# A change to a kernel

A Trainium2 kernel in Tile. Each change is traced through the code before it is run; then its result is given, and at the end why.

## The reference

~~~python
import jax, jax.numpy as jnp
from jax import lax
import numpy as np
D_MODEL = 2048
BATCH = 1
SEQ = 256
DEPTH = 1
MIX_WIDTH = D_MODEL
CHUNK = 128
SGU_HEADS = 8
SGU_WIDTH = MIX_WIDTH // 2
SGU_HEAD_DIM = SGU_WIDTH // SGU_HEADS
RET_HEADS = 8
RET_WIDTH = MIX_WIDTH - SGU_WIDTH
RET_HEAD_DIM = RET_WIDTH // RET_HEADS
IN_WIDTH = 2 * SGU_WIDTH + 4 * RET_WIDTH
D_FF = ((8 * D_MODEL // 3 + 255) // 256) * 256
ROPE_BASE = 10000.0
EPS = 1e-6
kernel_name = "hybrid_sgu_retention_block"
def _rms(x, g):
    xf = x.astype(jnp.float32)
    y = xf * lax.rsqrt(jnp.mean(xf * xf, axis=-1, keepdims=True) + EPS)
    return (y * g.astype(jnp.float32)).astype(x.dtype)
def _rotary(x, pos):
    half = x.shape[-1] // 2
    inv = 1.0 / (ROPE_BASE ** (jnp.arange(half, dtype=jnp.float32) / half))
    ang = pos.astype(jnp.float32)[:, None] * inv[None, :]
    cos = jnp.cos(ang)[None, :, None, :]
    sin = jnp.sin(ang)[None, :, None, :]
    x1, x2 = x[..., :half], x[..., half:]
    return jnp.concatenate([x1 * cos - x2 * sin, x1 * sin + x2 * cos], axis=-1)
def _spatial_gate(u, v, ln_g, ln_b, w_s, b_s):
    B, S, _ = u.shape
    nc = S // CHUNK
    u = u.reshape(B, nc, CHUNK, SGU_HEADS, SGU_HEAD_DIM).astype(jnp.float32)
    v = v.reshape(B, nc, CHUNK, SGU_HEADS, SGU_HEAD_DIM).astype(jnp.float32)
    mu = jnp.mean(v, axis=-1, keepdims=True)
    var = jnp.mean(jnp.square(v - mu), axis=-1, keepdims=True)
    vn = (v - mu) * lax.rsqrt(var + EPS) * ln_g.astype(jnp.float32) + ln_b.astype(jnp.float32)
    causal = jnp.tril(jnp.ones((CHUNK, CHUNK), dtype=jnp.float32))
    ws = w_s.astype(jnp.float32) * causal[None]
    mixed = jnp.einsum('hts,bnshd->bnthd', ws, vn) + b_s.astype(jnp.float32).T[:, :, None]
    return (u * mixed).reshape(B, S, SGU_WIDTH)
def _retention(q, k, v, g, gn_g, gn_b, pos):
    B, S, _ = q.shape
    nc = S // CHUNK
    H, Dk = RET_HEADS, RET_HEAD_DIM
    q = _rotary(q.astype(jnp.float32).reshape(B, S, H, Dk), pos)
    k = _rotary(k.astype(jnp.float32).reshape(B, S, H, Dk), pos) * (Dk ** -0.5)
    q = q.reshape(B, nc, CHUNK, H, Dk)
    k = k.reshape(B, nc, CHUNK, H, Dk)
    v = v.astype(jnp.float32).reshape(B, nc, CHUNK, H, Dk)
    log_gamma = jnp.log(1.0 - jnp.exp2(-5.0 - jnp.arange(H, dtype=jnp.float32)))
    idx = jnp.arange(CHUNK, dtype=jnp.float32)
    diff = idx[:, None] - idx[None, :]
    decay = jnp.where(diff[None] >= 0,
                      jnp.exp(jnp.maximum(diff, 0.0)[None] * log_gamma[:, None, None]), 0.0)
    zeta = jnp.exp((CHUNK - 1.0 - idx)[None, :] * log_gamma[:, None])
    xi = jnp.exp((idx + 1.0)[None, :] * log_gamma[:, None])
    gamma_c = jnp.exp(CHUNK * log_gamma)
    scores = jnp.einsum('bnihd,bnjhd->bnhij', q, k) * decay[None, None]
    intra = jnp.einsum('bnhij,bnjhe->bnihe', scores, v)
    kv_chunk = jnp.einsum('bnjhd,bnjhe,hj->nbhde', k, v, zeta)
    def step(R, kv):
        return gamma_c[None, :, None, None] * R + kv, R
    _, R_prev = lax.scan(step, jnp.zeros((B, H, Dk, Dk), jnp.float32), kv_chunk)
    inter = jnp.einsum('bnihd,nbhde,hi->bnihe', q, R_prev, xi)
    o = intra + inter
    mu = jnp.mean(o, axis=-1, keepdims=True)
    var = jnp.mean(jnp.square(o - mu), axis=-1, keepdims=True)
    o = (o - mu) * lax.rsqrt(var + EPS) * gn_g.astype(jnp.float32) + gn_b.astype(jnp.float32)
    o = o.reshape(B, S, RET_WIDTH)
    return jax.nn.silu(g.astype(jnp.float32)) * o
def setup_inputs(seed: int = 0) -> dict:
    key = jax.random.key(seed)
    ks = jax.random.split(key, 18)
    f = jnp.float32
    n = lambda k, shape, s: jax.random.normal(k, shape, f) * s
    return {
        "x": jax.random.normal(ks[0], (BATCH, SEQ, D_MODEL), f),
        "norm1_g": 1.0 + n(ks[1], (DEPTH, D_MODEL), 0.02),
        "w_in": n(ks[2], (DEPTH, D_MODEL, IN_WIDTH), D_MODEL ** -0.5),
        "sgu_ln_g": 1.0 + n(ks[3], (DEPTH, SGU_HEADS, SGU_HEAD_DIM), 0.02),
        "sgu_ln_b": n(ks[4], (DEPTH, SGU_HEADS, SGU_HEAD_DIM), 0.02),
        "w_spatial": n(ks[5], (DEPTH, SGU_HEADS, CHUNK, CHUNK), CHUNK ** -0.5),
        "b_spatial": 1.0 + n(ks[6], (DEPTH, SGU_HEADS, CHUNK), 0.02),
        "ret_gn_g": 1.0 + n(ks[7], (DEPTH, RET_HEADS, RET_HEAD_DIM), 0.02),
        "ret_gn_b": n(ks[8], (DEPTH, RET_HEADS, RET_HEAD_DIM), 0.02),
        "w_out": n(ks[9], (DEPTH, MIX_WIDTH, D_MODEL), MIX_WIDTH ** -0.5),
        "norm2_g": 1.0 + n(ks[10], (DEPTH, D_MODEL), 0.02),
        "w_gate": n(ks[11], (DEPTH, D_MODEL, D_FF), D_MODEL ** -0.5),
        "w_up": n(ks[12], (DEPTH, D_MODEL, D_FF), D_MODEL ** -0.5),
        "w_down": n(ks[13], (DEPTH, D_FF, D_MODEL), D_FF ** -0.5),
        "final_norm_g": 1.0 + n(ks[14], (D_MODEL,), 0.02),
    }
def reference(x, norm1_g, w_in, sgu_ln_g, sgu_ln_b, w_spatial, b_spatial, ret_gn_g, ret_gn_b,
              w_out, norm2_g, w_gate, w_up, w_down, final_norm_g):
    S = x.shape[1]
    pos = jnp.arange(S, dtype=jnp.int32)
    splits = [SGU_WIDTH, 2 * SGU_WIDTH, 2 * SGU_WIDTH + RET_WIDTH,
              2 * SGU_WIDTH + 2 * RET_WIDTH, 2 * SGU_WIDTH + 3 * RET_WIDTH]
    for l in range(DEPTH):
        h = _rms(x, norm1_g[l])
        proj = jnp.einsum('bsd,de->bse', h, w_in[l])
        u, v_s, q, k, v_r, g = jnp.split(proj, splits, axis=-1)
        y_sgu = _spatial_gate(u, v_s, sgu_ln_g[l], sgu_ln_b[l], w_spatial[l], b_spatial[l])
        y_ret = _retention(q, k, v_r, g, ret_gn_g[l], ret_gn_b[l], pos)
        mixed = jnp.concatenate([y_sgu, y_ret], axis=-1).astype(x.dtype)
        x = x + jnp.einsum('bse,ed->bsd', mixed, w_out[l])
        h2 = _rms(x, norm2_g[l])
        a = jax.nn.silu(jnp.einsum('bsd,df->bsf', h2, w_gate[l])) * jnp.einsum('bsd,df->bsf', h2, w_up[l])
        x = x + jnp.einsum('bsf,fd->bsd', a, w_down[l])
    return _rms(x, final_norm_g)
_first_inputs = setup_inputs
def setup_inputs(seed=0):
    import zlib
    import numpy as np
    out = dict(_first_inputs(seed))
    spreads = {}
    factors = {'sgu_ln_g': 7.903,
     'sgu_ln_b': 7.821,
     'b_spatial': 5.05,
     'ret_gn_g': 8.0,
     'ret_gn_b': 8.0,
     'norm2_g': 5.061,
     'final_norm_g': 2.783}
    for name, (base, spread) in spreads.items():
        noise = np.random.default_rng([zlib.crc32(name.encode()), seed]).standard_normal(out[name].shape)
        drawn = base * np.exp(spread * noise) if base else spread * noise
        out[name] = __import__('jax').numpy.asarray(drawn.astype(out[name].dtype))
    for name, factor in factors.items():
        out[name] = (out[name] * factor).astype(out[name].dtype)
    return out
_narrow_inputs = setup_inputs
def setup_inputs(seed=0):
    out = dict(_narrow_inputs(seed))
    wider = {'sgu_ln_g': 4.13,
     'sgu_ln_b': 4.11,
     'b_spatial': 3.97,
     'ret_gn_g': 4.27,
     'ret_gn_b': 4.52,
     'final_norm_g': 3.13}
    for name, times in wider.items():
        mean = out[name].mean()
        out[name] = (mean + times * (out[name] - mean)).astype(out[name].dtype)
    return out
_drawn_inputs = setup_inputs
def setup_inputs(seed=0):
    import zlib
    import numpy as np
    out = dict(_drawn_inputs(seed))
    spreads = {}
    factors = {}
    for name, (base, spread) in spreads.items():
        noise = np.random.default_rng([zlib.crc32(name.encode()), seed]).standard_normal(out[name].shape)
        drawn = base * np.exp(spread * noise) if base else spread * noise
        out[name] = __import__('jax').numpy.asarray(drawn.astype(out[name].dtype))
    for name, factor in factors.items():
        out[name] = (out[name] * factor).astype(out[name].dtype)
    return out
~~~

## The kernel

This version passes the check below.

~~~python
import itertools
from contextlib import ExitStack
import concourse.bass as bass
import concourse.tile as tile
from concourse import mybir
from concourse._compat import with_exitstack
F32 = mybir.dt.float32
F32R = mybir.dt.float32r
I32 = mybir.dt.int32
AF = mybir.ActivationFunctionType
ALU = mybir.AluOpType
PSUM = bass.MemoryType.PSUM
P = 128
S = 256
NT = S // P
D = 2048
KD = D // P
H = 8
SGU = 1024
DFF = 5632
KF = DFF // P
NC = 512
HC = NC // P
NF = DFF // NC
EPS = 1e-6
PAD_BIG = 480
PAD_BASE = 40
SEVEN_GU = (1, 3, 5)
WARM = 10
@with_exitstack
def block_kernel(ctx: ExitStack, tc: tile.TileContext, a: dict, out: bass.AP):
    nc = tc.nc
    big = ctx.enter_context(tc.tile_pool(name="big", bufs=1))
    wp = ctx.enter_context(tc.tile_pool(name="wp", bufs=3))
    base = ctx.enter_context(tc.tile_pool(name="base", bufs=1))
    acc = ctx.enter_context(tc.tile_pool(name="acc", bufs=4, space=PSUM))
    sm = ctx.enter_context(tc.tile_pool(name="sm", bufs=4, space=PSUM))
    def mm(o, l, r, start, stop):
        nc.tensor.matmul(o, lhsT=l, rhs=r, start=start, stop=stop)
    def split(src, cols, step):
        parts = []
        for c in range(0, cols, step):
            hi = wp.tile([P, step], F32R, name="hi", bufs=4, padded_shape=[P, 1024])
            lo = wp.tile([P, step], F32R, name="lo", bufs=4, padded_shape=[P, 1024])
            nc.scalar.copy(hi, src[:, c:c + step])
            nc.vector.tensor_tensor(out=lo, in0=src[:, c:c + step], in1=hi.bitcast(F32), op=ALU.subtract)
            parts.append((hi, lo))
        return parts
    def load_piece(src, step=1024):
        raw = wp.tile([P, 2048], F32, name="raw", bufs=3)
        nc.sync.dma_start(raw, src)
        return split(raw, 2048, step)
    def rsqrt(v, n, pool):
        t = pool.tile([P, n], I32, name="rs_t", bufs=2, padded_shape=[P, 8])
        y = pool.tile([P, n], I32, name="rs_y", bufs=2, padded_shape=[P, 8])
        w = pool.tile([P, n], F32, name="rs_w", bufs=2, padded_shape=[P, 8])
        nc.vector.tensor_single_scalar(t, v.bitcast(I32), 1, op=ALU.logical_shift_right)
        nc.vector.tensor_scalar(out=y, in0=t, scalar1=-1.0, scalar2=float(0x5F3759DF), op0=ALU.mult, op1=ALU.add)
        yf = y.bitcast(F32)
        for i in range(3):
            r = pool.tile([P, n], F32, name="rs_r", bufs=6, padded_shape=[P, 8])
            nc.vector.tensor_tensor(out=w, in0=yf, in1=yf, op=ALU.mult)
            nc.vector.scalar_tensor_tensor(out=w, in0=w, scalar=-0.5, in1=v, op0=ALU.mult, op1=ALU.mult)
            nc.vector.scalar_tensor_tensor(out=r, in0=w, scalar=1.5, in1=yf, op0=ALU.add, op1=ALU.mult)
            yf = r
        return yf
    def row_rstd(parts, pool):
        n = parts.shape[1]
        v = pool.tile([P, 1], F32, name="rs_v", bufs=2)
        nc.vector.tensor_reduce(out=v, in_=parts[:, 0:n - 1], op=ALU.add, axis=mybir.AxisListType.X)
        nc.vector.tensor_scalar(out=v, in0=v, scalar1=1.0 / D, scalar2=EPS, op0=ALU.mult, op1=ALU.add)
        w = pool.tile([P, 1], F32, name="rs_u", bufs=2)
        nc.vector.tensor_scalar(
            out=w, in0=parts[:, n - 1:n], scalar1=1.0 / D, scalar2=v, op0=ALU.mult, op1=ALU.add)
        return rsqrt(w, 1, pool)
    big.tile([P, PAD_BIG], F32, name="pad_big")
    base.tile([P, PAD_BASE], F32, name="pad_base")
    x_sb = [big.tile([P, D], F32, name=f"x{n}") for n in range(NT)]
    hT = [big.tile([P, 4, 2 * S], F32R, name=f"hT{i}") for i in range(4)]
    mT = [big.tile([P, 4, 2 * S], F32R, name=f"mT{i}") for i in range(4)]
    head = base.tile([P, 2 * KD + 2 * S], F32, name="head")
    cols = head[:, 0:2 * KD]
    ident = base.tile([P, P], F32, name="ident")
    ones = base.tile([P, P], F32, name="ones")
    sq1 = base.tile([P, NT, 4], F32, name="sq1")
    sq2 = base.tile([P, NT, 4], F32, name="sq2")
    sq3 = base.tile([P, NT, 4], F32, name="sq3")
    def gemm_tok(lT, pieces, order, todo=(), apart=0):
        ps = [acc.tile([P, NC], F32, name="acc") for _ in range(NT)]
        todo = dict(todo)
        k_first, k_last = 4 * order[0], 4 * order[-1] + 3
        def row_tile(n, ks):
            for k, wh, wl in ks:
                ah = lT[k // 4][:, k % 4, n * P:(n + 1) * P]
                al = lT[k // 4][:, k % 4, S + n * P:S + (n + 1) * P]
                mm(ps[n], ah, wh, k == k_first, False)
                mm(ps[n], ah, wl, False, False)
                mm(ps[n], al, wh, False, k == k_last)
        kept = []
        for i, g in enumerate(order):
            for f in todo.get(i, ()):
                f()
            parts = pieces(g)
            per = 4 // len(parts)
            ks = [
                (4 * g + per * j + q, hi[:, q * NC:(q + 1) * NC], lo[:, q * NC:(q + 1) * NC])
                for j, (hi, lo) in enumerate(parts) for q in range(per)
            ]
            if i < len(order) - apart:
                for k in ks:
                    for n in range(NT):
                        row_tile(n, [k])
            else:
                kept += ks
        if kept:
            for n in range(NT):
                row_tile(n, kept)
        return ps
    p1 = ExitStack()
    mix = p1.enter_context(tc.tile_pool(name="mix", bufs=1))
    nc.vector.memset(ones, 1.0)
    for _ in range(WARM):
        ps = sm.tile([P, NC], F32, name="sm")
        mm(ps[:, 0:P], ones, ones, True, True)
    warm = mix.tile([P, 1], F32, name="warm")
    nc.scalar.activation(warm, ones[:, 0:1], AF.Silu)
    def work():
        return mix.tile([P, NC], F32, name="work", bufs=22)
    def const8():
        return mix.tile([P, H, P], F32, name="const8", bufs=2)
    first = []
    for g in range(4):
        raw = wp.tile([P, 2048], F32, name="raw", bufs=3)
        xt = [work() for _ in range(2)]
        for j in range(2):
            if g == 0 and j == 0:
                nc.sync.dma_start(head, a["head"])
                xt[0] = head[:, 2 * KD:2 * KD + 2 * S]
            else:
                nc.sync.dma_start(xt[j], a["xT"][2 * g + j])
            if g == 0:
                for c in range(2 * j, 2 * j + 2):
                    nc.sync.dma_start(raw[:, c * NC:(c + 1) * NC], a["w_in"][0, g][:, c * NC:(c + 1) * NC])
        if g > 0:
            nc.sync.dma_start(raw, a["w_in"][0, g])
        if g == 0:
            first += split(raw[:, 0:NC], NC, NC)
        for q in range(4):
            k = 4 * g + q
            src = xt[q // 2][:, q % 2 * S:(q % 2 + 1) * S]
            nc.scalar.activation(hT[g][:, q, 0:S], src, AF.Copy, scale=cols[:, k:k + 1])
            nc.vector.scalar_tensor_tensor(
                out=hT[g][:, q, S:2 * S], in0=src, scalar=cols[:, k:k + 1],
                in1=hT[g][:, q, 0:S].bitcast(F32), op0=ALU.mult, op1=ALU.subtract)
            if g == 0 and q < 3:
                first += split(raw[:, (q + 1) * NC:(q + 2) * NC], NC, NC)
        if g > 0:
            first.append(split(raw, 2048, NC if g == 1 else 1024))
    first = [first[0:4]] + first[4:]
    csn = mix.tile([P, NT, 2, 64], F32, name="csn")
    wsT, xi = const8(), const8()
    tril = mix.tile([P, P], F32, name="tril")
    vecs = mix.tile([P, 2 * H], F32, name="vecs")
    bs, zeta = vecs[:, 0:H], vecs[:, H:2 * H]
    gains = {}
    def load_x():
        for n in range(NT):
            nc.sync.dma_start(x_sb[n], a["x"][n * P:(n + 1) * P])
        nc.sync.dma_start(csn, a["csn"])
    def load_gains(i):
        gains[i] = mix.tile([P, 2, SGU], F32, name="gains")
        nc.sync.dma_start(gains[i], a["gains"][2 * i:2 * i + 2].partition_broadcast(P))
    def load_sgu():
        nc.sync.dma_start(wsT, a["wsT"])
        nc.sync.dma_start(tril, a["tril"])
        nc.sync.dma_start(vecs, a["vecs"])
        nc.gpsimd.tensor_tensor(out=wsT, in0=wsT, in1=tril.unsqueeze(1).broadcast_to([P, H, P]), op=ALU.mult)
    def load_xi():
        nc.sync.dma_start(ident, a["ident"])
        nc.sync.dma_start(xi, a["xi"].partition_broadcast(P))
    def load_decay():
        st["decay"] = const8()
        nc.sync.dma_start(st["decay"], a["decay"])
    def sumsq(src, dst):
        junk = wp.tile([P, NC], mybir.dt.bfloat16, name="junk", bufs=1)
        nc.scalar.activation(junk, src, AF.Square, accum_out=dst)
    rstd1, cosr, sinr, nsinr = [], [], [], []
    def stats1():
        for n in range(NT):
            for c in range(4):
                sumsq(x_sb[n][:, c * NC:(c + 1) * NC], sq1[:, n, c:c + 1])
            r = base.tile([P, 1], F32, name=f"rstd1_{n}")
            nc.vector.tensor_copy(r, row_rstd(sq1[:, n, :], base))
            rstd1.append(r)
            for lst, src, f in ((cosr, csn[:, n, 0, :], 1.0), (sinr, csn[:, n, 1, :], 1.0), (nsinr, csn[:, n, 1, :], -1.0)):
                t = mix.tile([P, 64], F32, name=f"rot{len(cosr)}{len(sinr)}{len(nsinr)}")
                nc.vector.tensor_scalar(out=t, in0=src, scalar1=r, scalar2=f, op0=ALU.mult, op1=ALU.mult)
                lst.append(t)
    def w_in_pieces(c):
        if c == 0:
            return lambda g: first[g]
        return lambda g: load_piece(a["w_in"][c, g])
    def heads(t):
        return t.rearrange("p (h d) -> p h d", h=HC)
    def norm_heads(src, dst, gi, half):
        st = mix.tile([P, HC, 6], F32, name="st", bufs=2)
        mv = mix.tile([P, HC, 2], F32, name="mv", bufs=2)
        v = mix.tile([P, HC], F32, name="var", bufs=2)
        for h in range(HC):
            nc.vector.bn_stats(out=st[:, h, :], in_=src[:, h * P:(h + 1) * P])
        for h in range(HC):
            nc.vector.bn_aggr(out=mv[:, h, :], in_=st[:, h, :])
        nc.vector.tensor_scalar(out=v, in0=mv[:, :, 1], scalar1=EPS, scalar2=None, op0=ALU.add)
        r = rsqrt(v, HC, mix)
        for h in range(HC):
            nc.vector.tensor_scalar(
                out=dst[:, h * P:(h + 1) * P], in0=src[:, h * P:(h + 1) * P],
                scalar1=mv[:, h, 0:1], scalar2=r[:, h:h + 1], op0=ALU.subtract, op1=ALU.mult)
        cs = slice(half * NC, (half + 1) * NC)
        nc.gpsimd.tensor_tensor(out=dst, in0=dst, in1=gains[gi][:, 0, cs], op=ALU.mult)
        nc.gpsimd.tensor_tensor(out=dst, in0=dst, in1=gains[gi][:, 1, cs], op=ALU.add)
    st = {}
    def scaled(ps, n):
        t = work()
        nc.scalar.activation(t, ps, AF.Copy, scale=rstd1[n])
        return t
    def evac_vs(half, ps):
        for n in range(NT):
            st["vs", half, n] = scaled(ps[n], n)
    def norm_vs(half):
        for n in range(NT):
            t = st["vs", half, n]
            norm_heads(t, t, 0, half)
    def evac_rot(key, half, ps):
        for n in range(NT):
            t = work()
            u = work()
            shape = [P, HC, 2, 64]
            p4, t4, u4 = (z.rearrange("p (h e d) -> p h e d", h=HC, e=2) for z in (ps[n], t, u))
            nc.vector.tensor_tensor(
                out=t4, in0=p4, in1=cosr[n].unsqueeze(1).unsqueeze(1).broadcast_to(shape), op=ALU.mult)
            half_shape = [P, HC, 64]
            nc.vector.tensor_tensor(
                out=u4[:, :, 0, :], in0=p4[:, :, 1, :], in1=nsinr[n].unsqueeze(1).broadcast_to(half_shape), op=ALU.mult)
            nc.vector.tensor_tensor(
                out=u4[:, :, 1, :], in0=p4[:, :, 0, :], in1=sinr[n].unsqueeze(1).broadcast_to(half_shape), op=ALU.mult)
            nc.gpsimd.tensor_tensor(out=t, in0=t, in1=u, op=ALU.add)
            st[key, half, n] = t
    def evac_vr(half, ps):
        for n in range(NT):
            t = scaled(ps[n], n)
            st["vr", half, n] = t
        z = work()
        nc.gpsimd.tensor_tensor(
            out=heads(z), in0=heads(st["vr", half, 0]),
            in1=zeta[:, half * HC:(half + 1) * HC].unsqueeze(2).broadcast_to([P, HC, P]), op=ALU.mult)
        st["vz", half] = z
    def evac_g(half, ps):
        for n in range(NT):
            t = work()
            nc.scalar.activation(t, ps[n], AF.Silu, scale=rstd1[n])
            nc.vector.tensor_tensor(out=t, in0=t, in1=st["on", half, n], op=ALU.mult)
            st["y", H // HC + half, n] = t
    def evac_u(half, ps):
        for n in range(NT):
            t = work()
            nc.vector.scalar_tensor_tensor(
                out=t, in0=ps[n], scalar=rstd1[n], in1=st["mb", half, n], op0=ALU.mult, op1=ALU.mult)
            st["y", half, n] = t
    def sgu(half):
        for n in range(NT):
            ps = sm.tile([P, NC], F32, name="sm")
            v = st["vs", half, n]
            for h in range(HC):
                mm(ps[:, h * P:(h + 1) * P], wsT[:, half * HC + h, :], v[:, h * P:(h + 1) * P], True, True)
            t = work()
            nc.vector.tensor_tensor(
                out=heads(t), in0=heads(ps),
                in1=bs[:, half * HC:(half + 1) * HC].unsqueeze(2).broadcast_to([P, HC, P]), op=ALU.add)
            st["mb", half, n] = t
    def turn(key, half):
        for n in range(NT):
            ps = sm.tile([P, NC], F32, name="sm")
            src = st[key, half, n]
            for h in range(HC):
                nc.tensor.transpose(ps[:, h * P:(h + 1) * P], src[:, h * P:(h + 1) * P], ident)
            t = work()
            nc.scalar.copy(t, ps)
            st[key + "T", half, n] = t
            if key == "q" and n == 1:
                t = work()
                nc.vector.tensor_tensor(
                    out=heads(t), in0=heads(ps), in1=xi[:, half * HC:(half + 1) * HC, :], op=ALU.mult)
                st["qx", half] = t
    def scores(half):
        for n in range(NT):
            ps = sm.tile([P, NC], F32, name="sm")
            q, k = st["qT", half, n], st["kT", half, n]
            for h in range(HC):
                hs = slice(h * P, (h + 1) * P)
                mm(ps[:, hs], k[:, hs], q[:, hs], True, True)
            t = work()
            nc.vector.tensor_tensor(
                out=heads(t), in0=heads(ps), in1=st["decay"][:, half * HC:(half + 1) * HC, :], op=ALU.mult)
            st["sc", half, n] = t
        ps = sm.tile([P, NC], F32, name="sm")
        for h in range(HC):
            hs = slice(h * P, (h + 1) * P)
            mm(ps[:, hs], st["k", half, 0][:, hs], st["vz", half][:, hs], True, True)
        t = work()
        nc.scalar.copy(t, ps)
        st["kv", half] = t
    def attend(half):
        for n in range(NT):
            ps = sm.tile([P, NC], F32, name="sm")
            for h in range(HC):
                hs = slice(h * P, (h + 1) * P)
                mm(ps[:, hs], st["sc", half, n][:, hs], st["vr", half, n][:, hs], True, n == 0)
                if n == 1:
                    mm(ps[:, hs], st["qx", half][:, hs], st["kv", half][:, hs], False, True)
            t = work()
            norm_heads(ps, t, 1, half)
            st["on", half, n] = t
    def turn_y(quarter):
        for n in range(NT):
            ps = sm.tile([P, NC], F32, name="sm")
            src = st["y", quarter, n]
            for h in range(HC):
                nc.tensor.transpose(ps[:, h * P:(h + 1) * P], src[:, h * P:(h + 1) * P], ident)
            hi = mT[quarter][:, :, n * P:(n + 1) * P]
            lo = mT[quarter][:, :, S + n * P:S + (n + 1) * P]
            nc.scalar.copy(hi, heads(ps))
            nc.vector.tensor_tensor(out=lo, in0=heads(ps), in1=hi.bitcast(F32), op=ALU.subtract)
    plan = [
        (lambda ps: evac_vs(0, ps), {}),
        (lambda ps: evac_vs(1, ps), {2: [load_x], 3: [stats1]}),
        (lambda ps: evac_rot("q", 0, ps), {1: [lambda: load_gains(0), lambda: norm_vs(0)], 2: [load_sgu], 3: [load_xi]}),
        (lambda ps: evac_rot("k", 0, ps), {0: [lambda: norm_vs(1)], 1: [lambda: sgu(0)], 2: [lambda: turn("q", 0)]}),
        (lambda ps: evac_vr(0, ps), {0: [lambda: sgu(1)], 1: [load_decay], 2: [lambda: turn("k", 0)], 3: [lambda: load_gains(1)]}),
        (lambda ps: evac_rot("q", 1, ps), {2: [lambda: scores(0)]}),
        (lambda ps: evac_rot("k", 1, ps), {2: [lambda: attend(0), lambda: turn("q", 1)]}),
        (lambda ps: evac_vr(1, ps), {2: [lambda: turn("k", 1)]}),
        (lambda ps: evac_g(0, ps), {2: [lambda: scores(1)]}),
        (lambda ps: evac_g(1, ps), {2: [lambda: attend(1), lambda: turn_y(2)]}),
        (lambda ps: evac_u(0, ps), {2: [lambda: turn_y(3)]}),
        (lambda ps: evac_u(1, ps), {2: [lambda: turn_y(0)]}),
    ]
    waiting = None
    for i, (evac, todo) in enumerate(plan):
        if i == 1:
            todo[3].append(waiting)
        ps = gemm_tok(hT, w_in_pieces(i), range(4), todo)
        if i == 0:
            waiting = lambda ps=ps, evac=evac: evac(ps)
        else:
            evac(ps)
    h2 = hT
    def residual1(c, n, ps, sq):
        xs = x_sb[n][:, c * NC:(c + 1) * NC]
        nc.vector.tensor_tensor(out=xs, in0=ps, in1=xs, op=ALU.add)
        sumsq(xs, sq[:, n, c:c + 1])
    def residual(c, ps, sq):
        for n in range(NT):
            residual1(c, n, ps[n], sq)
    def sums_of(x11, x12, x21, x22, dst):
        t = ff.tile([P, 4, P], F32, name="sums", bufs=1)
        nc.vector.tensor_tensor(out=t[:, 0, :], in0=x21, in1=x22, op=ALU.add)
        nc.vector.tensor_tensor(out=t[:, 1, :], in0=x21, in1=x11, op=ALU.subtract)
        nc.vector.tensor_tensor(out=t[:, 2, :], in0=t[:, 0, :], in1=x11, op=ALU.subtract)
        nc.vector.tensor_tensor(out=t[:, 3, :], in0=x12, in1=t[:, 2, :], op=ALU.subtract)
        nc.scalar.copy(dst[:, 0, :, :], t)
        nc.vector.tensor_tensor(out=dst[:, 1, :, :], in0=t, in1=dst[:, 0, :, :].bitcast(F32), op=ALU.subtract)
    def turn_x(c):
        for half in range(2):
            ps = sm.tile([P, NC], F32, name="sm")
            for j in range(2):
                k = 4 * c + 2 * half + j
                for n in range(NT):
                    nc.tensor.transpose(
                        ps[:, j * S + n * P:j * S + (n + 1) * P], x_sb[n][:, k * P:(k + 1) * P], ident)
            for j in range(2):
                k = 4 * c + 2 * half + j
                g2 = cols[:, KD + k:KD + k + 1]
                src = ps[:, j * S:(j + 1) * S]
                nc.scalar.activation(h2[c][:, 2 * half + j, 0:S], src, AF.Copy, scale=g2)
                nc.vector.scalar_tensor_tensor(
                    out=h2[c][:, 2 * half + j, S:2 * S], in0=src, scalar=g2,
                    in1=h2[c][:, 2 * half + j, 0:S].bitcast(F32), op0=ALU.mult, op1=ALU.subtract)
            p = 2 * c + half
            if p in SEVEN_GU:
                hf = ff.tile([P, 2, S], F32, name="hf", bufs=1)
                for j in range(2):
                    g2 = cols[:, KD + 2 * p + j:KD + 2 * p + j + 1]
                    nc.scalar.activation(hf[:, j, :], ps[:, j * S:(j + 1) * S], AF.Copy, scale=g2)
                sums_of(hf[:, 0, 0:P], hf[:, 1, 0:P], hf[:, 0, P:], hf[:, 1, P:], h2s[p])
    for c in range(4):
        todo = {3: [lambda: turn_y(1)]} if c == 0 else {2: [lambda: turn_x(c - 1)]}
        ps = gemm_tok(mT, lambda g: load_piece(a["w_out"][c, g]), [2, 3, 0, 1], todo)
        residual(c, ps, sq2)
        if c == 0:
            p1.close()
            ff = ctx.enter_context(tc.tile_pool(name="ff", bufs=1))
            h2s = {p: ff.tile([P, 2, 4, P], F32R, name=f"h2s{p}") for p in SEVEN_GU}
    af = [ff.tile([P, 4, S], F32, name=f"af{j}") for j in range(NF)]
    rstd2 = []
    def pair_classic(src):
        return load_piece(src)
    odd = itertools.count()
    def pair_seven(src):
        raw = wp.tile([P, 2048], F32, name="raw", bufs=3)
        nc.sync.dma_start(raw, src)
        b12, b22, b21 = raw[:, 0:NC], raw[:, 2 * NC:3 * NC], raw[:, 3 * NC:]
        t = big.tile([P, 4 * NC], F32, name=f"mT{next(odd) % 2}")
        t13, t24 = t[:, 0:2 * NC], t[:, 2 * NC:]
        (plain,) = split(raw[:, NC:3 * NC], 2 * NC, 2 * NC)
        nc.vector.tensor_tensor(
            out=t13.rearrange("p (b c) -> p b c", b=2), in0=b12.unsqueeze(1).broadcast_to([P, 2, NC]),
            in1=raw[:, NC:3 * NC].rearrange("p (b c) -> p b c", b=2), op=ALU.subtract)
        nc.vector.tensor_tensor(out=t24[:, 0:NC], in0=b22, in1=t13[:, 0:NC], op=ALU.subtract)
        nc.vector.tensor_tensor(out=t24[:, NC:], in0=b21, in1=t24[:, 0:NC], op=ALU.subtract)
        (one,) = split(t13, 2 * NC, 2 * NC)
        (last,) = split(b21, NC, NC)
        (two,) = split(t24, 2 * NC, 2 * NC)
        cut = lambda part, h: tuple(x[:, h * NC:(h + 1) * NC] for x in part)
        return {1: cut(plain, 0), 3: cut(plain, 1), 5: cut(one, 0), 7: cut(one, 1),
                6: cut(two, 0), 4: cut(two, 1), 2: cut(last, 0)}
    def three(bank, left, right, start, stop):
        (lh, ll), (rh, rl) = left, right
        mm(bank, lh, rh, start, False)
        mm(bank, lh, rl, False, False)
        mm(bank, ll, rh, False, stop)
    odd_quad = itertools.count()
    def quad(src, order, seven, left, forms, todo=(), apart=0):
        todo = dict(todo)
        bank = {k: acc.tile([P, NC], F32, name="acc") for k in ("11", "12", "21", "22")}
        begun, mixed = set(), {}
        last7 = max([i for i, p in enumerate(order) if p in seven], default=-1)
        classic_left = [p for p in order if p not in seven]
        if seven:
            for k in (1, 5, 7, 6):
                bank[k] = sm.tile([P, NC], F32, name="sm")
        where = {1: 1, 2: "11", 3: "12", 4: "21", 5: 5, 6: 6, 7: 7}
        def go(b, l, r, stop):
            three(bank[b], l, r, b not in begun, stop)
            begun.add(b)
        kept = []
        for i, p in enumerate(order):
            for f in todo.get(i, ()):
                f()
            if p in seven:
                right = pair_seven(src(p))
                for k in (1, 3, 5, 7, 2, 6, 4) if i else (1, 5, 7, 6, 3, 2, 4):
                    whole = i == len(order) - 1 if isinstance(where[k], str) else i == last7
                    go(where[k], forms(p, k), right[k], whole)
                if i == last7:
                    t = big.tile([P, 4, NC], F32, name=f"mT{2 + next(odd_quad) % 2}")
                    t1, v, w, z = (t[:, i, :] for i in range(4))
                    nc.scalar.copy(t1, bank[1])
                    nc.vector.tensor_tensor(out=v, in0=bank[6], in1=t1, op=ALU.add)
                    nc.vector.tensor_tensor(out=w, in0=bank[5], in1=v, op=ALU.add)
                    nc.vector.tensor_tensor(out=z, in0=bank[7], in1=w, op=ALU.add)
                    nc.vector.tensor_tensor(out=v, in0=bank[7], in1=v, op=ALU.add)
                    mixed = {"11": t1, "12": w, "21": v, "22": z}
                continue
            (h0, l0), (h1, l1) = pair_classic(src(p))
            cut = lambda h, l, c: (h[:, c * NC:(c + 1) * NC], l[:, c * NC:(c + 1) * NC])
            right = {"12": cut(h0, l0, 0), "11": cut(h0, l0, 1), "22": cut(h1, l1, 0), "21": cut(h1, l1, 1)}
            todo_rows = [(p, right, i == len(order) - 1)]
            if i >= len(order) - apart:
                kept += todo_rows
                if i < len(order) - 1:
                    continue
                todo_rows, kept = kept, []
            for r in "12":
                for p_, right_, end in todo_rows:
                    for m in "12":
                        for c in "12":
                            go(r + c, left(p_, r + m), right_[m + c], end and m == "2")
        return bank, mixed
    def left_of(hi_lo):
        def left(p, rm):
            r, m = int(rm[0]) - 1, int(rm[1]) - 1
            return hi_lo(2 * p + m, r)
        return left
    def h2_at(k, r):
        h = h2[k // 4][:, k % 4, :]
        return h[:, r * P:(r + 1) * P], h[:, S + r * P:S + (r + 1) * P]
    h2_left = left_of(h2_at)
    def h2_forms(p, k):
        if k in (1, 2, 4):
            return h2_left(p, {1: "11", 2: "12", 4: "22"}[k])
        j = {5: 0, 7: 1, 6: 2, 3: 3}[k]
        return h2s[p][:, 0, j, :], h2s[p][:, 1, j, :]
    def finish_up(j, bank, mixed):
        rows = []
        for r in range(NT):
            g, u = bank[f"{r + 1}1"], bank[f"{r + 1}2"]
            if mixed:
                gs, us = mixed[f"{r + 1}1"], mixed[f"{r + 1}2"]
                nc.vector.tensor_tensor(out=gs, in0=g, in1=gs, op=ALU.add)
                nc.vector.tensor_tensor(out=us, in0=u, in1=us, op=ALU.add)
                g, u = gs, us
            sg = ff.tile([P, NC], F32, name="sg", bufs=2)
            t = u if mixed else ff.tile([P, NC], F32, name="ar", bufs=4)
            nc.scalar.activation(sg, g, AF.Silu, scale=rstd2[r])
            nc.vector.scalar_tensor_tensor(out=t, in0=u, scalar=rstd2[r], in1=sg, op0=ALU.mult, op1=ALU.mult)
            rows.append(t)
        return rows
    def turn_a(j, rows):
        for half in range(2):
            ps = sm.tile([P, NC], F32, name="sm")
            for q in range(2):
                f = 2 * half + q
                for n in range(NT):
                    nc.tensor.transpose(ps[:, q * S + n * P:q * S + (n + 1) * P], rows[n][:, f * P:(f + 1) * P], ident)
            nc.scalar.copy(af[j][:, 2 * half:2 * half + 2, :], ps.rearrange("p (q t) -> p q t", q=2))
    def norm2():
        for n in range(NT):
            r = base.tile([P, 1], F32, name=f"rstd2_{n}")
            nc.vector.tensor_copy(r, row_rstd(sq2[:, n, :], base))
            rstd2.append(r)
    waiting = None
    for j in range(NF):
        todo = {}
        if j == 0:
            todo[5] = [lambda: turn_x(3), norm2]
        else:
            todo[6] = [waiting]
        bank, mixed = quad(lambda p: a["w_gu"][j, p], range(KD // 2), SEVEN_GU, h2_left, h2_forms, todo)
        rows = finish_up(j, bank, mixed)
        waiting = lambda j=j, rows=rows: turn_a(j, rows)
    gf = big.tile([P, D], F32, name="hT3")
    nc.gpsimd.dma_start(gf, a["gf"].partition_broadcast(P))
    def a_split():
        made = {}
        def at(k, r):
            j = k // 4
            if j not in made:
                h = big.tile([P, 2, 4, S], F32R, name=f"hT{next(odd) % 3}")
                hi, lo = h[:, 0], h[:, 1]
                nc.scalar.copy(hi, af[j])
                nc.vector.tensor_tensor(out=lo, in0=af[j], in1=hi.bitcast(F32), op=ALU.subtract)
                made[j] = hi, lo
            return tuple(x[:, k % 4, r * P:(r + 1) * P] for x in made[j])
        return left_of(at)
    for c in range(2):
        todo = {6: [waiting]} if c == 0 else {}
        bank, _ = quad(lambda p: a["w_down"][c, p], range(KF // 2), (), a_split(), None, todo, 2 if c else 0)
        for n in range(NT):
            for m in range(2):
                residual1(2 * c + m, n, bank[f"{n + 1}{m + 1}"], sq3)
        if c == 0:
            for m in range(2):
                for n in range(NT):
                    xs = x_sb[n][:, m * NC:(m + 1) * NC]
                    nc.gpsimd.tensor_tensor(out=xs, in0=xs, in1=gf[:, m * NC:(m + 1) * NC], op=ALU.mult)
    for n in range(NT):
        r = row_rstd(sq3[:, n, :], base)
        for c in (0, 2, 1, 3):
            xs = x_sb[n][:, c * NC:(c + 1) * NC]
            if c >= 2:
                nc.vector.scalar_tensor_tensor(
                    out=xs, in0=xs, scalar=r, in1=gf[:, c * NC:(c + 1) * NC], op0=ALU.mult, op1=ALU.mult)
            elif c == 0:
                nc.scalar.activation(xs, xs, AF.Copy, scale=r)
            else:
                nc.scalar.activation(xs, xs, AF.Copy, scale=r)
            nc.sync.dma_start(out[n * P:(n + 1) * P, c * NC:(c + 1) * NC], xs)
_PLAN = [2, 3, 4, 6, 8, 5, 7, 9, 10, 11, 0, 1]
def _chunks(w, order=None):
    k, n = w.shape
    w = w.reshape(k // 512, 4, P, n // NC, NC)
    if order is not None:
        w = w[:, :, :, order]
    return w.transpose(3, 0, 2, 1, 4).reshape(n // NC, k // 512, P, 4 * NC)
def _pairs(w1, w2):
    import numpy as np
    k, n = w1.shape
    w = np.stack([np.asarray(v).reshape(k // 256, 2, P, n // NC, NC) for v in (w2, w1)])
    return w.transpose(4, 1, 3, 2, 0, 5).reshape(n // NC, k // 256, P, 4 * NC)
def _constants():
    import numpy as np
    f = np.float32
    half = P // 2
    e = (np.arange(half, dtype=f) / f(half)).astype(np.float64)
    inv = (f(1) / np.power(10000.0, e).astype(f)).astype(f)
    ang = np.arange(S, dtype=f)[:, None] * inv[None, :]
    csn = np.stack([np.cos(ang), np.sin(ang)], axis=1).astype(f)
    csn = csn.reshape(NT, P, 2, half).transpose(1, 0, 2, 3)
    lg = np.log1p(-np.exp2(-5.0 - np.arange(H)))
    idx = np.arange(P, dtype=np.float64)
    diff = idx[None, :] - idx[:, None]
    scale = P ** -0.5
    decay = np.where(diff[:, None, :] >= 0, np.exp(np.maximum(diff, 0)[:, None, :] * lg[None, :, None]), 0.0) * scale
    zeta = np.exp((P - 1.0 - idx)[:, None] * lg[None, :]) * scale
    xi = np.exp((idx + 1.0)[None, :] * lg[:, None])
    return {
        "csn": csn,
        "decay": decay.astype(f),
        "zeta": zeta.astype(f),
        "xi": xi.astype(f),
        "tril": (diff >= 0).astype(f),
        "ident": np.eye(P, dtype=f),
    }
def kernel(x, norm1_g, w_in, sgu_ln_g, sgu_ln_b, w_spatial, b_spatial, ret_gn_g, ret_gn_b,
           w_out, norm2_g, w_gate, w_up, w_down, final_norm_g):
    import numpy as np
    import concourse.bacc as bacc
    from concourse.bass_utils import run_bass_kernel_spmd
    c = _constants()
    x2 = np.asarray(x)[0]
    xT = x2.T.reshape(KD // 2, 2, P, S).transpose(0, 2, 1, 3).reshape(KD // 2, P, 2 * S)
    def col(v):
        return np.asarray(v).reshape(KD, P).T
    arrays = {
        "x": x2,
        "xT": xT,
        "head": np.concatenate([col(norm1_g[0]), col(norm2_g[0]), xT[0]], axis=1),
        "w_in": _chunks(np.asarray(w_in)[0], _PLAN),
        "w_out": _chunks(np.asarray(w_out)[0]),
        "w_gu": _pairs(np.asarray(w_gate)[0], np.asarray(w_up)[0]),
        "w_down": _pairs(*(np.asarray(w_down)[0].reshape(DFF, 2, 2, NC)[:, :, i].reshape(DFF, D // 2) for i in range(2))),
        "wsT": np.asarray(w_spatial)[0].transpose(2, 0, 1),
        "vecs": np.concatenate([np.asarray(b_spatial)[0].T, c["zeta"]], axis=1),
        "gains": np.stack([np.asarray(v)[0].reshape(SGU) for v in (sgu_ln_g, sgu_ln_b, ret_gn_g, ret_gn_b)]),
        "gf": np.asarray(final_norm_g),
        "csn": c["csn"],
        "decay": c["decay"],
        "xi": c["xi"],
        "tril": c["tril"],
        "ident": c["ident"],
    }
    nc = bacc.Bacc("TRN2", target_bir_lowering=False, num_devices=1)
    feeds, args = {}, {}
    for name, v in arrays.items():
        v = np.ascontiguousarray(v)
        feeds[f"in_{name}"] = v
        args[name] = nc.dram_tensor(f"in_{name}", v.shape, mybir.dt.from_np(v.dtype), kind="ExternalInput").ap()
    out = nc.dram_tensor("out_0", (S, D), F32, kind="ExternalOutput").ap()
    with tile.TileContext(nc) as tc:
        block_kernel(tc, args, out)
    r = run_bass_kernel_spmd(nc, [feeds], core_ids=[0])
    return r.results[0]["out_0"].reshape(1, S, D)
~~~

## The check

Each version is built for the chip and then run in the instruction-level simulator with its race detector on. The run must end, and the outputs must be finite and agree with the reference within bounds. A version can fail by a data race, a semaphore race, a deadlock, NaN or inf, wrong values, a read of memory that it has not written, or a refusal by the build. The simulator fills memory that was never written with NaN and refuses most reads of bytes that still belong to an earlier tile. Tile gives a tile its slot at its first write; tiles of one tag take their slots in the order in which the code first writes them, while other ready work may be reordered; a deadlock over slots is found when the kernel is built.

## Change 1, to the kernel above

~~~diff
--- before.py
+++ after.py
@@ -50,20 +50,25 @@
         raw = wp.tile([P, 2048], F32, name="raw", bufs=3)
         nc.sync.dma_start(raw, src)
         return split(raw, 2048, step)
-    def rsqrt(v, n, pool):
-        t = pool.tile([P, n], I32, name="rs_t", bufs=2, padded_shape=[P, 8])
-        y = pool.tile([P, n], I32, name="rs_y", bufs=2, padded_shape=[P, 8])
-        w = pool.tile([P, n], F32, name="rs_w", bufs=2, padded_shape=[P, 8])
+    def rsqrt(v, shape, pool, name):
+        t = pool.tile([P] + shape, I32, name=name + "t", bufs=2)
+        g = pool.tile([P] + shape, I32, name=name + "g", bufs=2)
         nc.vector.tensor_single_scalar(t, v.bitcast(I32), 1, op=ALU.logical_shift_right)
-        nc.vector.tensor_scalar(out=y, in0=t, scalar1=-1.0, scalar2=float(0x5F3759DF), op0=ALU.mult, op1=ALU.add)
-        yf = y.bitcast(F32)
+        nc.vector.tensor_scalar(out=g, in0=t, scalar1=-1.0, scalar2=float(0x5F3759DF), op0=ALU.mult, op1=ALU.add)
+        y = g.bitcast(F32)
         for i in range(3):
-            r = pool.tile([P, n], F32, name="rs_r", bufs=6, padded_shape=[P, 8])
-            nc.vector.tensor_tensor(out=w, in0=yf, in1=yf, op=ALU.mult)
-            nc.vector.scalar_tensor_tensor(out=w, in0=w, scalar=-0.5, in1=v, op0=ALU.mult, op1=ALU.mult)
-            nc.vector.scalar_tensor_tensor(out=r, in0=w, scalar=1.5, in1=yf, op0=ALU.add, op1=ALU.mult)
-            yf = r
-        return yf
+            w = pool.tile([P] + shape, F32, name=name + "w", bufs=2)
+            r = pool.tile([P] + shape, F32, name=name + "r", bufs=6)
+            if shape == [1]:
+                nc.vector.tensor_scalar(out=w, in0=y, scalar1=y, scalar2=v, op0=ALU.mult, op1=ALU.mult)
+                nc.vector.tensor_scalar(out=w, in0=w, scalar1=-0.5, scalar2=1.5, op0=ALU.mult, op1=ALU.add)
+                nc.vector.tensor_tensor(out=r, in0=w, in1=y, op=ALU.mult)
+            else:
+                nc.vector.tensor_tensor(out=w, in0=y, in1=y, op=ALU.mult)
+                nc.vector.scalar_tensor_tensor(out=w, in0=w, scalar=-0.5, in1=v, op0=ALU.mult, op1=ALU.mult)
+                nc.vector.scalar_tensor_tensor(out=r, in0=w, scalar=1.5, in1=y, op0=ALU.add, op1=ALU.mult)
+            y = r
+        return y
     def row_rstd(parts, pool):
         n = parts.shape[1]
         v = pool.tile([P, 1], F32, name="rs_v", bufs=2)
@@ -72,7 +77,7 @@
         w = pool.tile([P, 1], F32, name="rs_u", bufs=2)
         nc.vector.tensor_scalar(
             out=w, in0=parts[:, n - 1:n], scalar1=1.0 / D, scalar2=v, op0=ALU.mult, op1=ALU.add)
-        return rsqrt(w, 1, pool)
+        return rsqrt(w, [1], pool, "rs_")
     big.tile([P, PAD_BIG], F32, name="pad_big")
     base.tile([P, PAD_BASE], F32, name="pad_base")
     x_sb = [big.tile([P, D], F32, name=f"x{n}") for n in range(NT)]
@@ -202,23 +207,28 @@
         return lambda g: load_piece(a["w_in"][c, g])
     def heads(t):
         return t.rearrange("p (h d) -> p h d", h=HC)
-    def norm_heads(src, dst, gi, half):
-        st = mix.tile([P, HC, 6], F32, name="st", bufs=2)
-        mv = mix.tile([P, HC, 2], F32, name="mv", bufs=2)
-        v = mix.tile([P, HC], F32, name="var", bufs=2)
-        for h in range(HC):
-            nc.vector.bn_stats(out=st[:, h, :], in_=src[:, h * P:(h + 1) * P])
-        for h in range(HC):
-            nc.vector.bn_aggr(out=mv[:, h, :], in_=st[:, h, :])
-        nc.vector.tensor_scalar(out=v, in0=mv[:, :, 1], scalar1=EPS, scalar2=None, op0=ALU.add)
-        r = rsqrt(v, HC, mix)
-        for h in range(HC):
-            nc.vector.tensor_scalar(
-                out=dst[:, h * P:(h + 1) * P], in0=src[:, h * P:(h + 1) * P],
-                scalar1=mv[:, h, 0:1], scalar2=r[:, h:h + 1], op0=ALU.subtract, op1=ALU.mult)
+    def norm_heads(srcs, dsts, gi, half):
+        mv = mix.tile([P, NT, HC, 2], F32, name="mv", bufs=2)
+        v = mix.tile([P, NT, HC], F32, name="var", bufs=2)
+        nb = mix.tile([P, NT, HC], F32, name="nb", bufs=2)
+        for n in range(NT):
+            st = mix.tile([P, HC, 6], F32, name="st", bufs=2)
+            for h in range(HC):
+                nc.vector.bn_stats(out=st[:, h, :], in_=srcs[n][:, h * P:(h + 1) * P])
+            for h in range(HC):
+                nc.vector.bn_aggr(out=mv[:, n, h, :], in_=st[:, h, :])
+        nc.vector.tensor_scalar(out=v, in0=mv[:, :, :, 1], scalar1=EPS, scalar2=None, op0=ALU.add)
+        r = rsqrt(v, [NT, HC], mix, "rh_")
+        nc.vector.scalar_tensor_tensor(out=nb, in0=mv[:, :, :, 0], scalar=-1.0, in1=r, op0=ALU.mult, op1=ALU.mult)
         cs = slice(half * NC, (half + 1) * NC)
-        nc.gpsimd.tensor_tensor(out=dst, in0=dst, in1=gains[gi][:, 0, cs], op=ALU.mult)
-        nc.gpsimd.tensor_tensor(out=dst, in0=dst, in1=gains[gi][:, 1, cs], op=ALU.add)
+        for n in range(NT):
+            dst = dsts[n]
+            for h in range(HC):
+                nc.scalar.activation(
+                    dst[:, h * P:(h + 1) * P], srcs[n][:, h * P:(h + 1) * P], AF.Identity,
+                    bias=nb[:, n, h:h + 1], scale=r[:, n, h:h + 1])
+            nc.vector.tensor_tensor(out=dst, in0=dst, in1=gains[gi][:, 0, cs], op=ALU.mult)
+            nc.vector.tensor_tensor(out=dst, in0=dst, in1=gains[gi][:, 1, cs], op=ALU.add)
     st = {}
     def scaled(ps, n):
         t = work()
@@ -228,9 +238,8 @@
         for n in range(NT):
             st["vs", half, n] = scaled(ps[n], n)
     def norm_vs(half):
-        for n in range(NT):
-            t = st["vs", half, n]
-            norm_heads(t, t, 0, half)
+        ts = [st["vs", half, n] for n in range(NT)]
+        norm_heads(ts, ts, 0, half)
     def evac_rot(key, half, ps):
         for n in range(NT):
             t = work()
@@ -311,6 +320,7 @@
         nc.scalar.copy(t, ps)
         st["kv", half] = t
     def attend(half):
+        outs = []
         for n in range(NT):
             ps = sm.tile([P, NC], F32, name="sm")
             for h in range(HC):
@@ -318,9 +328,11 @@
                 mm(ps[:, hs], st["sc", half, n][:, hs], st["vr", half, n][:, hs], True, n == 0)
                 if n == 1:
                     mm(ps[:, hs], st["qx", half][:, hs], st["kv", half][:, hs], False, True)
-            t = work()
-            norm_heads(ps, t, 1, half)
-            st["on", half, n] = t
+            outs.append(ps)
+        ts = [work() for _ in range(NT)]
+        norm_heads(outs, ts, 1, half)
+        for n in range(NT):
+            st["on", half, n] = ts[n]
     def turn_y(quarter):
         for n in range(NT):
             ps = sm.tile([P, NC], F32, name="sm")
~~~

### Trace

1. Hunks in order.
- `rsqrt(v, shape, pool, name)`: tags become `name+"t"`, `"g"`, `"w"`, `"r"`; `padded_shape` is gone; `w` is allocated per iteration; a `[1]` branch uses `tensor_scalar` with pointer scalars.
- `row_rstd`: calls `rsqrt(w, [1], pool, "rs_")` in pool `base`.
- `norm_heads`: takes both row tiles; `mv` and `var` gain an NT axis; `nb` is new; normalisation moves to ScalarE `Identity` with bias and scale; the gain multiply and add move from GpSimd to VectorE.
- `norm_vs`: passes two `work` tiles as both source and destination.
- `attend`: keeps two `sm` banks, takes two `work` tiles, normalises both, then fills `st["on", half, n]`.

2. `rsqrt` with shape `[1]`. Does the algebra hold? `tensor_scalar(out=w, in0=y, scalar1=y, scalar2=v, op0=ALU.mult, op1=ALU.mult)` gives y·y·v. The next line gives 1.5 − 0.5·y²·v, and `tensor_tensor(out=r, in0=w, in1=y, op=ALU.mult)` gives the Newton step. Trip 0 has y = `g.bitcast(F32)`, trip 1 has y = r0, trip 2 has y = r1, and r2 is returned. That is the old recurrence with the factors regrouped. Both pointer scalars are [P,1] fp32, which satisfies the Trainium skill's vector engine page: two [P,1] scalars must share a dtype. All operands are in SBUF from partition 0, so no quadrant difference arises.

3. Is a pointer scalar written just before by the same engine read stale? The hazard is real on the raw engine, but these are Tile instructions over tracked tiles: g, r and v are ordinary operands whose read-after-write dependence Tile turns into a wait. `row_rstd` uses the same form, `scalar2=v` directly after the write of `v`.

4. Slots of `rsqrt`. Tag `w` has 2 slots and 3 tiles per call: w0 in slot 0, w1 in slot 1, w2 in slot 0. w0's last reader is the write of r0, which precedes r1 and w2 in the dependence chain, so nothing waits on a later instruction. Tag `r` has 6 slots and 3 tiles per call, so call 3's r0 takes call 1's r0 slot, whose last reader was call 1's r1. At the end, the two `row_rstd(sq3...)` results are two tiles among six slots. Tags `rs_v` and `rs_u` do not collide with `rs_t`, `rs_g`, `rs_w`, `rs_r`. No cycle is found.

5. `rsqrt` with shape `[NT, HC]`. `t`, `g`, `w`, `r` are [128,2,4]. `v` is [128,2,4] and `v.bitcast(I32)` keeps the shape. The else branch uses tensors of equal shape throughout. The single-scalar shift and the −1 multiply with the magic add are unchanged per element.

6. Space is tight, so the first phase is summed in bytes per partition, with small tiles padded to 32.
- `big`: 1920 + 2·8192 + 8·8192 = 83840.
- `wp`: raw 24576, hi 16384, lo 16384, junk 1024 = 58368.
- `base`: 160 + 2176 + 512 + 512 + 96 + 384 for rs tags + 128 for `rs_v`/`rs_u` + 128 for rstd tiles = 4096. The new [P,1] tiles pad to 32, so this does not grow.
- `mix` before: work 45056, const8 8192, gains 8192, csn 1024, rot 1536, tril 512, vecs 64, warm 32, st 192, mv 64, var 64, rs tags 384 = 65312.
- `mix` after: `mv` is 64·2 = 128, `nb` adds 64, `var` is 32·2 = 64, rh tags are 384; total 65440.

The new total is 211744, under the limit of about 208 KiB. As a cross-check, the unchanged later phase holds `ff` = h2s 12288 + af 45056 + hf 2048 + sums 2048 + sg 4096 = 65536 (`ar` is never allocated, as `mixed` is always filled where `finish_up` runs). That phase totals 211840, which already fits and exceeds 211744.

7. `norm_heads` statistics. For n=0, `st` is a fresh tile; h = 0..3 write `st[:, h, :]`, then `bn_aggr` writes `mv[:, 0, h, :]`. For n=1 the second `st` slot is used and `mv[:, 1, h, :]` is filled. All 16 values of `mv` are written before `mv[:, :, :, 1]` is read as [128,2,4]. The local `st` shadows the dictionary, but the function never needs the dictionary. `nb` = mean·(−1)·r, all [128,2,4]. Every byte read has a writer.

8. `nc.scalar.activation(dst..., srcs[n]..., AF.Identity, bias=nb[:, n, h:h + 1], scale=r[:, n, h:h + 1])`. Is the result right? The Trainium skill's ScalarE page gives func(scale·in + bias), so this is r·x − mean·r = (x − mean)·r. Bias and scale may be per-partition [128,1] operands, and that page lists identity at a 1 ULP budget. Could cancellation hurt? Head means here come from near-zero-centred random rows, so |mean|·r is of order one at most; fp32 rounding stays near 1e-7.

9. `norm_vs` is in place: `norm_heads(ts, ts, 0, half)`. Each activation reads and writes the same 128 columns with identical patterns, after `bn_stats` on both tiles, since `r` depends on them. `sgu` reads the tiles after the last VectorE add, ordered by Tile. `norm_vs(0)` runs at plan 2 trip 1, after `evac_vs(0)` at plan 1 trip 3; `norm_vs(1)` runs after `evac_vs(1)`.

10. Gains. `load_gains(0)` precedes `norm_vs(0)`. `gains` has one slot; `load_gains(1)` at plan 4 trip 3 follows the last reader, `norm_vs(1)` at plan 3 trip 0. Moving the reader from GpSimd to VectorE changes no order in the code. The operands are [128,512] SBUF on both sides.

11. `attend` in PSUM. n=0 takes one `sm` bank, n=1 a second, and both are held until the activations. Four slots exist. The following `turn("q", 1)` takes two more, and its next need waits only for ScalarE reads that depend on earlier VectorE work. Does any of that earlier work need a later PE instruction? `bn_stats` needs only the matmuls of the two banks, so no cycle exists. Per bank and head, the start matmul for h is followed at once by its accumulate when n=1, so a later start does not interrupt an open sum.

12. Bank conflict in `attend`: ScalarE reads a bank only after `r`, hence after all VectorE reads of both banks. PE reuse of the bank waits for the tile's release.

13. `work` slots. Before, on0 was first written before the n=1 matmuls; now on0 and on1 are first written after both, in code order. By then `sc`, `qx`, `kv` and `vr` of that half have had their last reads, so the demand at each allocation is no larger than before. `evac_g` reads `st["on", half, n]` at plans 8 and 9, after `attend(0)` at plan 6 and `attend(1)` within plan 9, ahead of `evac_g(1)`.

14. Weighing. No fault survived. The riskiest new access is ScalarE's read of `srcs[n]` in PSUM with both banks held; it closes on `bufs=4` for `sm` and on the dependence through `r` and `nb`. SBUF is second and closes at 211744 bytes. The forecast is that the build fits, the run ends and the values agree.

Verdict before the run: it passes the check (chance of passing: 91 in 100).

### Result

The version passed the check.

## Why change 1 passed

A near version produced NaN or inf:

~~~text
NonfiniteError: rs_r_3287 has 20 nonfinite elements, 15.625%
~~~

From that version to this one:

~~~diff
--- before.py
+++ after.py
@@ -52,10 +52,22 @@
         return split(raw, 2048, step)
     def rsqrt(v, shape, pool, name):
-        y, w, r = (pool.tile([P] + shape, F32, name=name + e, bufs=2) for e in "ywr")
-        nc.vector.tensor_scalar(out=y, in0=v, scalar1=-0.5, scalar2=None, op0=ALU.add)
-        nc.vector.tensor_tensor(out=w, in0=y, in1=y, op=ALU.mult)
-        nc.vector.scalar_tensor_tensor(out=w, in0=w, scalar=-0.5, in1=v, op0=ALU.mult, op1=ALU.mult)
-        nc.vector.scalar_tensor_tensor(out=r, in0=w, scalar=1.5, in1=y, op0=ALU.add, op1=ALU.mult)
-        return r
+        t = pool.tile([P] + shape, I32, name=name + "t", bufs=2)
+        g = pool.tile([P] + shape, I32, name=name + "g", bufs=2)
+        nc.vector.tensor_single_scalar(t, v.bitcast(I32), 1, op=ALU.logical_shift_right)
+        nc.vector.tensor_scalar(out=g, in0=t, scalar1=-1.0, scalar2=float(0x5F3759DF), op0=ALU.mult, op1=ALU.add)
+        y = g.bitcast(F32)
+        for i in range(3):
+            w = pool.tile([P] + shape, F32, name=name + "w", bufs=2)
+            r = pool.tile([P] + shape, F32, name=name + "r", bufs=6)
+            if shape == [1]:
+                nc.vector.tensor_scalar(out=w, in0=y, scalar1=y, scalar2=v, op0=ALU.mult, op1=ALU.mult)
+                nc.vector.tensor_scalar(out=w, in0=w, scalar1=-0.5, scalar2=1.5, op0=ALU.mult, op1=ALU.add)
+                nc.vector.tensor_tensor(out=r, in0=w, in1=y, op=ALU.mult)
+            else:
+                nc.vector.tensor_tensor(out=w, in0=y, in1=y, op=ALU.mult)
+                nc.vector.scalar_tensor_tensor(out=w, in0=w, scalar=-0.5, in1=v, op0=ALU.mult, op1=ALU.mult)
+                nc.vector.scalar_tensor_tensor(out=r, in0=w, scalar=1.5, in1=y, op0=ALU.add, op1=ALU.mult)
+            y = r
+        return y
     def row_rstd(parts, pool):
         n = parts.shape[1]
~~~

The easiest place to break was the rewritten `rsqrt`. It holds because its first guess follows the magnitude of `v`: `tensor_single_scalar(t, v.bitcast(I32), 1, op=ALU.logical_shift_right)`, then the multiply by -1 and add of `0x5F3759DF`, halve and negate the exponent. Three Newton steps from there converge whatever the row's mean square. The `[1]` branch only regroups the factors of the old recurrence. This rule comes from the code's arithmetic.

The near version guessed `y` as v - 0.5 and took one step. For large v its result grows as about -0.5·v^4, which overflows fp32 above roughly 5e9. The message fits: 20 nonfinite elements at 15.625% means 128 elements, a [P,1] tile, and `rs_r` carries the prefix `rs_` that `row_rstd` passes, not the `rh_` of `norm_heads`. For `x` near unit mean square the poor guess gives about 0.69, which is finite, so the overflow likely came in a later call on `sq2` or `sq3`, after wrong scales had inflated the rows; the message does not name the call.

The remaining risks also close: `bias=nb` with `scale=r` gives (x - mean)·r, both `sm` banks fit in `bufs=4`, and SBUF sums to 211744 of about 212,800 bytes.

The trace in hindsight. Step 2 decided it, with step 5: the recurrence is the old one regrouped, and the shift and magic add are kept. Recounting step 6 gives 83840 + 58368 + 4096 + 65440 = 211744, and the later phase 211840, as stated. Step 8 rested partly on a guess about the data, that |mean|·r is of order one at most; the pass shows the error stayed within bounds on these inputs, not the size itself. The pass settles the doubts of steps 6, 11 and 13 about space and slot order in this build. The final ranking named the two held banks as riskiest and did not single out the guess in `rsqrt`, which the near run shows to be the fragile part. Nothing here was run on a chip.

To carry over. When a change rewrites a Newton reciprocal square root, check that the first guess tracks the exponent of its argument over every caller's range, and that regrouped factors give the same step.
